# A change to a kernel

A Trainium2 kernel in Tile. Each change is traced through the code before it is run; then its result is given, and at the end why.

## The inputs

From the reference program:

~~~python
D_MODEL = 1024
BATCH = 1
SEQ = 1024
DEPTH = 2
N_EVEN = (DEPTH + 1) // 2
N_ODD = DEPTH // 2
ALPHA = (2.0 * DEPTH) ** 0.25
BETA = (8.0 * DEPTH) ** -0.25
LN_EPS = 1e-5
CONV_DIM = D_MODEL // 2
CONV_WIDTH = 31
SGU_DIM = D_MODEL // 2
SGU_GROUPS = 4
SGU_GROUP_DIM = SGU_DIM // SGU_GROUPS
CHUNK = 128
AB_IN = 2 * CONV_DIM + 2 * SGU_DIM
AB_MIX = CONV_DIM + SGU_DIM
RWKV_HEAD = 64
RWKV_HEADS = D_MODEL // RWKV_HEAD
DECAY_LORA = 64
AAA_LORA = 64
GATE_LORA = 128
GN_EPS = 64e-5
FFN_HIDDEN = -(-8 * D_MODEL // (3 * 256)) * 256
kernel_name = 'hybrid_conv_sgu_rwkv7_deepnorm'
~~~

The reference program's inputs, by name, type and shape:

~~~text
x: float32 [1, 1024, 1024]
ab_w_in: float32 [1, 1024, 2048]
ab_b_in: float32 [1, 2048]
conv_w: float32 [1, 31, 1, 512]
conv_b: float32 [1, 512]
conv_norm_g: float32 [1, 512]
conv_norm_b: float32 [1, 512]
sgu_norm_g: float32 [1, 512]
sgu_norm_b: float32 [1, 512]
sgu_w: float32 [1, 4, 128, 128]
sgu_b: float32 [1, 4, 128]
ab_w_out: float32 [1, 1024, 1024]
ab_b_out: float32 [1, 1024]
rwkv_mu: float32 [1, 6, 1024]
rwkv_w_rkv: float32 [1, 3, 1024, 1024]
rwkv_w0: float32 [1, 1024]
rwkv_w_w1: float32 [1, 1024, 64]
rwkv_w_w2: float32 [1, 64, 1024]
rwkv_a0: float32 [1, 1024]
rwkv_a_w1: float32 [1, 1024, 64]
rwkv_a_w2: float32 [1, 64, 1024]
rwkv_g_w1: float32 [1, 1024, 128]
rwkv_g_w2: float32 [1, 128, 1024]
rwkv_k_k: float32 [1, 1024]
rwkv_k_a: float32 [1, 1024]
rwkv_r_k: float32 [1, 16, 64]
rwkv_ln_g: float32 [1, 1024]
rwkv_ln_b: float32 [1, 1024]
rwkv_w_out: float32 [1, 1024, 1024]
ffn_w_in: float32 [2, 1024, 5632]
ffn_w_out: float32 [2, 2816, 1024]
ln_mix_g: float32 [2, 1024]
ln_mix_b: float32 [2, 1024]
ln_ffn_g: float32 [2, 1024]
ln_ffn_b: float32 [2, 1024]
~~~

## The kernel

This version passes the check below. Parts that the changes do not touch are left out, as marked.

~~~python
from contextlib import ExitStack
import itertools
import math
import concourse.bass as bass
import concourse.tile as tile
from concourse import mybir
from concourse.masks import make_identity
F32 = mybir.dt.float32
F32R = mybir.dt.float32r
F16 = mybir.dt.float16
U8 = mybir.dt.uint8
U32 = mybir.dt.uint32
AF = mybir.ActivationFunctionType
ALU = mybir.AluOpType
PSUM = bass.MemoryType.PSUM
DRAM = bass.MemoryType.DRAM
P = 128
D = 1024
T = 1024
KT = 8
TH = 512
HID = 2816
NHT = HID // P
TAPS = 31
ALPHA = 4.0 ** 0.25
LN_EPS = 1e-5
GN_EPS = 64e-5
CDEC = math.exp(-0.5)
NH = 16
COLS = [("b_in", 12), ("conv_w", 4 * TAPS), ("conv_b", 4), ("cn_g", 4), ("cn_b", 4),
        ("mu", 48), ("w0", 8), ("a0", 8), ("k_k", 8), ("k_a", 8), ("r_k", 8),
        ("mix0_g", 8), ("mix0_b", 8), ("ffn0_g", 8), ("ffn0_b", 8), ("mix1_g", 8), ("mix1_b", 8)]
COFF = {}
_o = 0
for _n, _c in COLS:
    COFF[_n] = _o
    _o += _c
NCOLS = _o
ROWS = ["ab_b_out", "mix0_g", "mix0_b", "ffn0_g", "ffn0_b", "mix1_g", "mix1_b", "ffn1_g", "ffn1_b",
        "rln_g", "rln_b"]
HROWS = ["b_v", "sn_g", "sn_b", "sgu_b"]
class Ctx:
    pass
def f(ap):
    return ap.bitcast(F32)
SLOT = 1056
N_ARENA, N_W, N_RAW, N_T = 32, 8, 3, 6
NB_A, NB_B, NB_C = 3, 3, 2
GF = 2
HG = 4
INV = 1
ORDER = "ECIDPICPICEICPICDIPICICDPIPICICPI"
SCAN_EARLY = 26
CONV_DVE = ((0, 0), (1, 0), (2, 0), (3, 0), (3, 1))
CONV_POOL = ((0, 1), (1, 1), (2, 1))
PUMP = dict(dve=7, pool=3)
def build(tc, xT, xtok, w_ab, w_abv, w_abo, cols, rows, hrows, sguw, f_in, f_out, w_r, w_k, w_v, w_o,
          l_w1, l_a1, l_g1, l_w2, l_a2, l_g2, out, dbg=None):
    nc = tc.nc
    c = Ctx()
    c.tc, c.nc = tc, nc
    with ExitStack() as es:
        setup(c, es, cols, rows, hrows)
        dram = es.enter_context(tc.tile_pool(name="dram", bufs=1, space=DRAM))
        xres = dram.tile([T, D], F32, name="xres")
        scr = {n: dram.tile([8, P, 8, P], F32, name=f"scr_{n}") for n in ("R", "K", "KN", "KA", "SW")}
        scrv = dram.tile([T, D], F32, name="scr_v")
        scry = dram.tile([T, D], F32, name="scr_y")
        def show(n, tiles):
            if dbg is not None and n in dbg:
                for i, a in enumerate(tiles):
                    nc.sync.dma_start(dbg[n][i * P:(i + 1) * P, :], a)
        xs, acc = phase_a(c, xT, xtok, w_ab, w_abv, w_abo, sguw)
        show("a", acc)
        x1 = ffn(c, 0, xs, acc, f_in, f_out, "ffn0", fp32_out=True, spill=xres)
        if dbg is not None and "b" in dbg:
            nc.sync.dma_start(dbg["b"], xres)
        scan = phase_d(c, scr, scrv, scry, l_g2)
        phase_c(c, x1, scr, scrv, w_r, w_k, w_v, l_w1, l_a1, l_g1, l_w2, l_a2, scan)
        if dbg is not None and "R" in dbg:
            for n in scr:
                nc.sync.dma_start(dbg[n], scr[n])
            nc.sync.dma_start(dbg["V"], scrv)
        for _ in scan:
            pass
        if dbg is not None and "Y" in dbg:
            nc.sync.dma_start(dbg["Y"], scry)
        xs, acc = phase_e(c, scry, xres, w_o)
        show("e", acc)
        ffn(c, 1, xs, acc, f_in, f_out, "ffn1", final=out)
def setup(c, es, cols, rows, hrows):
    nc, tc = c.nc, c.tc
    const = es.enter_context(tc.tile_pool(name="const", bufs=1))
    c.pool = es.enter_context(tc.tile_pool(name="arena", bufs=1))
    c.psum = es.enter_context(tc.tile_pool(name="psum", bufs=1, space=PSUM))
    c.const = const
    colt = const.tile([P, NCOLS], F32, name="colt")
    nc.sync.dma_start(colt, cols)
    c.col = lambda n, i=0: colt[:, COFF[n] + i:COFF[n] + i + 1]
    c.colr = lambda n, i, k: colt[:, COFF[n] + i:COFF[n] + i + k]
    c.row = lambda n: rows[ROWS.index(n):ROWS.index(n) + 1, :]
    c.hrow = lambda n: hrows[HROWS.index(n):HROWS.index(n) + 1, :]
    c.ident = const.tile([P, P], F32, name="ident")
    make_identity(nc, c.ident)
    c.mhalf = const.tile([P, 64], F32, name="mhalf")
    nc.vector.memset(c.mhalf, -0.5)
def big(c, name, dtype=F32, cols=1024):
    t = c.pool.tile([P, SLOT * 4 // mybir.dt.size(dtype)], dtype, name=name, tag="big", bufs=N_ARENA)
    return t[:, 0:cols]
def tmp(c, name, dtype=F32):
    return c.pool.tile([P, 512], dtype, name=name, tag="t", bufs=N_T)
def small(c, shape, name, tag, bufs=4):
    return c.pool.tile(shape, F32, name=name, tag=tag, bufs=bufs)
def bank(c, which, name, shape=None, dtype=F32):
    return c.psum.tile(shape or [P, 512], dtype, name=name, tag="ps" + which,
                       bufs=dict(a=NB_A, b=NB_B, c=NB_C)[which])
def bcast_row(c, row_ap, n, name):
    t = c.pool.tile([P, 1024], F32, name=name, tag="row", bufs=2)
    c.nc.sync.dma_start(t[:, 0:n], row_ap[:, 0:n].to_broadcast([P, n]))
    return t
def raw_load(c, src, n=1024):
    raw = c.pool.tile([P, 1024], F32, name="wraw", tag="wraw", bufs=N_RAW)
    c.nc.sync.dma_start(raw[:, 0:n], src)
    return raw
def load_unit(c, src, arena=False, lo_eng=None):
    nc = c.nc
    raw = raw_load(c, src)
    if arena:
        hi, lo = big(c, "whi", F32R), big(c, "wlo", F32R)
    else:
        hi = c.pool.tile([P, 1024], F32R, name="whi", tag="w", bufs=N_W)
        lo = c.pool.tile([P, 1024], F32R, name="wlo", tag="w", bufs=N_W)
    nc.scalar.copy(hi, raw)
    (lo_eng or nc.vector).tensor_tensor(lo, raw, f(hi), op=ALU.subtract)
    return hi, lo
def split(c, hi, lo, src, on_act=True, eng=None):
    nc = c.nc
    if on_act:
        nc.scalar.copy(hi, src)
    else:
        nc.vector.tensor_copy(hi, src)
    return (eng or nc.vector).tensor_tensor(lo, src, f(hi), op=ALU.subtract)
def pace(c, ins):
    c.tc.add_manual_dep(ins.ins, c.last_mm.ins.name, mybir.DependencyInfo(
        mybir.DependencyClass.NoSync, mybir.DependencyReason.SCHED_ONLY), reason="pace")
    return ins
def act_half(c, name):
    r = []
    for q in range(4):
        hi = big(c, f"{name}h", F32R).rearrange("p (k t) -> p k t", k=2)
        lo = big(c, f"{name}l", F32R).rearrange("p (k t) -> p k t", k=2)
        r.append((hi, lo))
    return r
def mm3(c, ps, lhs, rhs, start, stop, ls, rs):
    nc = c.nc
    (ah, al), (bh, bl) = lhs, rhs
    nc.tensor.matmul(ps, ls(ah), rs(bh), start=start, stop=False)
    nc.tensor.matmul(ps, ls(ah), rs(bl), start=False, stop=False)
    c.last_mm = nc.tensor.matmul(ps, ls(al), rs(bh), start=False, stop=stop)
def proj_T(c, ps, unit, xs, m=P):
    for k in range(KT):
        mm3(c, ps, unit, xs[k // 2], k == 0, k == KT - 1, lambda w: w[:, k * m:(k + 1) * m],
            lambda a: a[:, k % 2, 0:TH])
def proj_tok(c, ps, units, xs, t, turn=None):
    for k in range(KT):
        mm3(c, ps, xs[k // 2], units[k // 2], k == 0, k == KT - 1, lambda a: a[:, k % 2, t * P:(t + 1) * P],
            lambda w: w[:, (k % 2) * 512:(k % 2) * 512 + 512])
        if turn:
            turn(k)
def norm_stats(c, n):
    return small(c, [P, n // 512, 6], "bst", f"bst{n // 512}")
def norm(c, dst, src, n, st=None):
    nc = c.nc
    if st is None:
        st = norm_stats(c, n)
        for i in range(n // 512):
            nc.vector.bn_stats(st[:, i, :], src[:, i * 512:(i + 1) * 512])
    mv = small(c, [P, 2], "bmv", "bmv")
    nc.vector.bn_aggr(mv, st)
    ve = small(c, [P, 1], "ve", "ve")
    nc.vector.tensor_scalar_add(ve, mv[:, 1:2], LN_EPS)
    r = small(c, [P, 1], "rstd", "rstd")
    nc.gpsimd.tensor_tensor(r, ve, c.mhalf[:, 0:1], op=ALU.pow)
    if dst is None:
        return mv[:, 0:1], r
    nb = small(c, [P, 1], "nb", "nb")
    nc.vector.scalar_tensor_tensor(nb, mv[:, 0:1], -1.0, r, op0=ALU.mult, op1=ALU.mult)
    nc.scalar.activation(dst, src, AF.Identity, bias=nb, scale=r)
def ln_to_T(c, acc, tt, gname, g_row, b_row, dest, fp32_out=False, st=None):
    nc = c.nc
    norm(c, acc, acc, D, st)
    h, col = tt // 4, (tt % 4) * P
    for q in range(2):
        pt = bank(c, "b", "pt", [P, 4, P])
        for j in range(4):
            nc.tensor.transpose(pt[:, j, :], acc[:, (q * 4 + j) * P:(q * 4 + j + 1) * P], c.ident)
        if not fp32_out:
            tm = tmp(c, "lntmp").rearrange("p (j t) -> p j t", j=4)
        for j in range(4):
            k = q * 4 + j
            d = dest[h][k // 2][:, k % 2, col:col + P] if fp32_out else tm[:, j, :]
            if j % 2 == 0:
                nc.vector.tensor_scalar(d, pt[:, j, :], c.col(gname + "_g", k), c.col(gname + "_b", k),
                                        op0=ALU.mult, op1=ALU.add)
            else:
                nc.scalar.activation(d, pt[:, j, :], AF.Identity, bias=c.col(gname + "_b", k),
                                     scale=c.col(gname + "_g", k))
        if not fp32_out:
            for e in range(2):
                hi, lo = dest[h][q * 2 + e]
                split(c, hi[:, :, col:col + P], lo[:, :, col:col + P], tm[:, 2 * e:2 * e + 2, :])
    nc.gpsimd.tensor_tensor(acc, acc, g_row, op=ALU.mult)
    nc.gpsimd.tensor_tensor(acc, acc, b_row, op=ALU.add)
def ln_rows(c, name):
    return bcast_row(c, c.row(name + "_g"), D, "g_row"), bcast_row(c, c.row(name + "_b"), D, "b_row")
def phase_a(c, xT, xtok, w_ab, w_abv, w_abo, sguw):
    nc = c.nc
    xs = []
    def load_x(h):
        xh = act_half(c, "x")
        for q in range(4):
            raw = raw_load(c, xT[h, :, q * 1024:(q + 1) * 1024])
            rv = raw.rearrange("p (k t) -> p k t", k=2)
            split(c, xh[q][0], xh[q][1], rv)
        xs.append(xh)
    yin = [None] * 4
    consts = {}
    def load_consts():
        ca, cb, cc = big(c, "ca"), big(c, "cb"), big(c, "cc")
        for d, n in ((ca[:, 0:512], "b_v"), (ca[:, 512:], "sn_g"), (cb[:, 0:512], "sn_b"), (cb[:, 512:], "sgu_b")):
            nc.sync.dma_start(d, c.hrow(n).to_broadcast([P, 512]))
            consts[n] = d
        wsT = cc[:, 0:512].rearrange("p (g t) -> p g t", g=4)
        nc.sync.dma_start(wsT, sguw)
        nc.gpsimd.affine_select(wsT, wsT, pattern=[[0, 4], [1, P]], compare_op=ALU.is_ge, fill=0.0, base=0,
                                channel_multiplier=-1)
        consts["wsT"] = wsT
    yz, acc = [None, None], [None] * 8
    queue, co = {}, []
    def pump(n=None):
        for k, g in list(queue.items()):
            for _ in range(n or PUMP[k]):
                if next(g, "end") == "end":
                    del queue[k]
                    break
    ready = set()
    done = {(j, h): False for j in range(4) for h in range(2)}
    def drain(h):
        while not all(done[j, h] for j in range(4)):
            pump(1)
    def in_proj():
        for j in range(4):
            wv, wg = load_unit(c, w_ab[j]), load_unit(c, w_ab[4 + j])
            if j == 0:
                load_x(1)
                load_consts()
            for h in range(2):
                pv = bank(c, "a", "pv")
                proj_T(c, pv, wv, xs[h])
                pump()
                pg = bank(c, "a", "pg")
                proj_T(c, pg, wg, xs[h])
                sg = tmp(c, "sg")
                nc.scalar.activation(sg, pg, AF.Sigmoid, bias=c.col("b_in", 4 + j))
                if j == h == 0:
                    co.extend([[big(c, "co").rearrange("p (k t) -> p k t", k=2) for _ in range(2)] for _ in range(2)])
                    queue.update(dve=conv_dve(), pool=conv_pool())
                if h == 0:
                    yin[j] = big(c, "yin", cols=30 + T)
                    nc.vector.memset(yin[j][:, 0:30], 0.0)
                nc.vector.scalar_tensor_tensor(yin[j][:, 30 + h * TH:30 + (h + 1) * TH], pv, c.col("b_in", j), sg,
                                               op0=ALU.add, op1=ALU.mult)
                ready.add((j, h))
                pump()
        u = [[big(c, "u").rearrange("p (k t) -> p k t", k=2) for _ in range(2)] for _ in range(2)]
        for j in range(4):
            wu = load_unit(c, w_ab[8 + j])
            for h in range(2):
                pu = bank(c, "a", "pu")
                proj_T(c, pu, wu, xs[h])
                nc.scalar.activation(u[h][j // 2][:, j % 2, :], pu, AF.Gelu_apprx_tanh, bias=c.col("b_in", 8 + j))
                pump()
        return u
    def v_proj(tt, units, v):
        p = bank(c, "a", "pvv")
        proj_tok(c, p, units, xs[tt // 4], tt % 4)
        v[tt] = tmp(c, "v")
        nc.vector.tensor_tensor(v[tt], p, consts["b_v"], op=ALU.add)
        nc.scalar.activation(v[tt], v[tt], AF.Gelu_apprx_tanh)
        mean, r = norm(c, None, v[tt], 512)
        nc.vector.scalar_tensor_tensor(v[tt], v[tt], mean, consts["sn_g"], op0=ALU.subtract, op1=ALU.mult)
        nc.vector.scalar_tensor_tensor(v[tt], v[tt], r, consts["sn_b"], op0=ALU.mult, op1=ALU.add)
    def v_mix(tt, v, u):
        h, t = tt // 4, tt % 4
        p = bank(c, "c", "psv", [P, 4, P])
        for g in range(4):
            nc.tensor.matmul(p[:, g, :], v[tt][:, g * P:(g + 1) * P], consts["wsT"][:, g, :], start=True, stop=True)
        z = tmp(c, "z").rearrange("p (g t) -> p g t", g=4)
        nc.vector.tensor_tensor(z, p, consts["sgu_b"].rearrange("p (g t) -> p g t", g=4), op=ALU.add)
        for e in range(2):
            ut = u[h][e][:, :, t * P:(t + 1) * P]
            nc.vector.tensor_tensor(ut, z[:, 2 * e:2 * e + 2, :], ut, op=ALU.mult)
        if t == 3:
            for e in range(2):
                split(c, yz[h][2 + e][0], yz[h][2 + e][1], u[h][e])
    def taps(j, h):
        return (co[h][j // 2][:, j % 2, :], lambda i: yin[j][:, h * TH + i:h * TH + i + TH],
                lambda i: c.col("conv_w", j * TAPS + i), c.col("conv_b", j))
    def conv_dve():
        for j, h in CONV_DVE:
            while (j, h) not in ready:
                yield
            o, src, w, b = taps(j, h)
            pace(c, nc.vector.tensor_scalar(o, src(0), w(0), b, op0=ALU.mult, op1=ALU.add))
            for i in range(1, TAPS):
                yield
                pace(c, nc.vector.scalar_tensor_tensor(o, src(i), w(i), o, op0=ALU.mult, op1=ALU.add))
            done[j, h] = True
            yield
    def conv_pool():
        ring = Ring(c, "ctap", 512, 2)
        for j, h in CONV_POOL:
            while (j, h) not in ready:
                yield
            o, src, w, b = taps(j, h)
            pace(c, nc.scalar.activation(o, src(0), AF.Identity, bias=b, scale=w(0)))
            for i in range(1, TAPS):
                yield
                t_ = ring()
                pace(c, nc.scalar.activation(t_, src(i), AF.Copy, scale=w(i)))
                nc.gpsimd.tensor_tensor(o, t_, o, op=ALU.add)
            done[j, h] = True
            yield
    def conv_norm(tt, yn):
        h, t = tt // 4, tt % 4
        pt = bank(c, "b", "ct", [P, 4, P])
        for j in range(4):
            nc.tensor.transpose(pt[:, j, :], co[h][j // 2][:, j % 2, t * P:(t + 1) * P], c.ident)
        yn[tt] = tmp(c, "yn")
        norm(c, yn[tt], pt.rearrange("p j t -> p (j t)"), 512)
    def conv_act(tt, yn):
        h, t = tt // 4, tt % 4
        p2 = bank(c, "b", "ct2", [P, 4, P])
        for j in range(4):
            nc.tensor.transpose(p2[:, j, :], yn[tt][:, j * P:(j + 1) * P], c.ident)
        ys = tmp(c, "ys").rearrange("p (j t) -> p j t", j=4)
        for j in range(4):
            nc.scalar.activation(ys[:, j, :], p2[:, j, :], AF.Silu, bias=c.col("cn_b", j), scale=c.col("cn_g", j))
        if t == 0:
            yz[h] = act_half(c, "yz")
        for e in range(2):
            hi, lo = yz[h][e]
            split(c, hi[:, :, t * P:(t + 1) * P], lo[:, :, t * P:(t + 1) * P], ys[:, 2 * e:2 * e + 2, :])
    xn = [None, None]
    load_x(0)
    c.scan = scan_const(c)
    u = in_proj()
    units = [load_unit(c, w_abv[q]) for q in range(4)]
    v, yn = {}, {}
    for tt in range(9):
        if tt < 8:
            v_proj(tt, units, v)
            pump()
        if tt == 0 or tt == 4:
            drain(tt // 4)
        if tt > 0:
            conv_act(tt - 1, yn)
            v_mix(tt - 1, v, u)
        if tt < 8:
            conv_norm(tt, yn)
    bo = [tmp(c, "bo_row") for _ in range(2)]
    for n in range(2):
        nc.sync.dma_start(bo[n], c.row("ab_b_out")[:, n * 512:(n + 1) * 512].to_broadcast([P, 512]))
    units = [load_unit(c, w_abo[q], arena=q < 4) for q in (4, 5, 6, 7, 0, 1, 2, 3)]
    rows_ = ln_rows(c, "mix0")
    def out_proj(tt):
        h, t = tt // 4, tt % 4
        a = acc[tt] = big(c, "acc")
        raw = raw_load(c, xtok[tt * P:(tt + 1) * P, :])
        nc.scalar.activation(a, raw, AF.Copy, scale=ALPHA)
        for n in range(2):
            s = slice(n * 512, (n + 1) * 512)
            nc.gpsimd.tensor_tensor(a[:, s], a[:, s], bo[n], op=ALU.add)
        for n in range(2):
            s = slice(n * 512, (n + 1) * 512)
            p = bank(c, "a", "po")
            for i, q in enumerate((4, 5, 6, 7, 0, 1, 2, 3)):
                mm3(c, p, yz[h][q // 2], units[i], i == 0, i == 7, lambda y: y[:, q % 2, t * P:(t + 1) * P],
                    lambda w: w[:, s])
            nc.vector.tensor_tensor(a[:, s], a[:, s], p, op=ALU.add)
    for tt in range(8):
        out_proj(tt)
        if tt % 4 == 3:
            xn[tt // 4] = act_half(c, "xm")
        if tt >= 4:
            ln_to_T(c, acc[tt - 4], tt - 4, "mix0", rows_[0], rows_[1], xn)
    for tt in range(4, 8):
        ln_to_T(c, acc[tt], tt, "mix0", rows_[0], rows_[1], xn)
    return xn, acc
def ffn(c, layer, xs, acc, f_in, f_out, lnname, fp32_out=False, final=None, spill=None):
    nc = c.nc
    g_row, b_row = ln_rows(c, lnname)
    def up(js):
        us = {}
        for j in js:
            us[j] = [load_unit(c, f_in[layer, 2 * j + e]) for e in range(2)]
            hs[j] = (big(c, "hh", F32R), big(c, "hl", F32R))
        if len(js) > 1 and js[0] == 0:
            order = [(j, h) for h in range(2) for j in js]
        else:
            order = [(j, h) for j in js for h in range(2)]
        for j, h in order:
            pp = []
            for u in us[j]:
                p = bank(c, "a", "pu")
                proj_T(c, p, u, xs[h])
                pp.append(p)
            sg = tmp(c, "sg")
            nc.scalar.activation(sg, pp[0], AF.Silu)
            nc.vector.tensor_tensor(sg, pp[1], sg, op=ALU.mult)
            split(c, hs[j][0][:, h * TH:(h + 1) * TH], hs[j][1][:, h * TH:(h + 1) * TH], sg)
    dest = []
    def down(js, hs, first, last):
        units = [load_unit(c, f_out[layer, j]) for j in js]
        for tt in range(8):
            a = acc[tt]
            if last:
                st[tt] = norm_stats(c, D)
            for n in range(2):
                p = bank(c, "bc"[n], "pd")
                for i in range(len(js)):
                    mm3(c, p, hs[i], units[i], i == 0, i == len(js) - 1,
                        lambda y: y[:, tt * P:(tt + 1) * P], lambda w: w[:, n * 512:(n + 1) * 512])
                an = a[:, n * 512:(n + 1) * 512]
                nc.vector.scalar_tensor_tensor(an, an, ALPHA if first else 1.0, p, op0=ALU.mult, op1=ALU.add)
                if last:
                    nc.vector.bn_stats(st[tt][:, n, :], an)
            if last and final is not None:
                ln_out(tt)
            elif last and tt > 0:
                ln(tt - 1)
        if last and final is None:
            ln(7)
    st = [None] * 8
    def ln_out(tt):
        a, rows_ = acc[tt], slice(tt * P, (tt + 1) * P)
        if tt in (0, 2, 4):
            norm(c, a, a, D, st[tt])
            nc.gpsimd.tensor_tensor(a, a, g_row, op=ALU.mult)
            nc.gpsimd.tensor_tensor(a, a, b_row, op=ALU.add)
            nc.sync.dma_start(final[rows_, :], a)
            return
        mean, r = norm(c, None, a, D, st[tt])
        for n in range(2):
            s = slice(n * 512, (n + 1) * 512)
            nc.vector.scalar_tensor_tensor(a[:, s], a[:, s], mean, g_row[:, s], op0=ALU.subtract, op1=ALU.mult)
            nc.vector.scalar_tensor_tensor(a[:, s], a[:, s], r, b_row[:, s], op0=ALU.mult, op1=ALU.add)
            (nc.sync if n else nc.scalar).dma_start(final[rows_, s], a[:, s])
    def ln(tt):
        a = acc[tt]
        if tt % 4 == 0:
            dest.append([big(c, "x1").rearrange("p (k t) -> p k t", k=2) for _ in range(4)] if fp32_out
                        else act_half(c, "xf"))
        ln_to_T(c, a, tt, lnname, g_row, b_row, dest, fp32_out=fp32_out, st=st[tt])
        if spill is not None:
            nc.sync.dma_start(spill[tt * P:(tt + 1) * P, :], a)
    hs = {}
    groups = [list(range(i, i + GF)) for i in range(0, NHT, GF)]
    up(groups[0])
    for g, pg in zip(groups[1:], groups[:-2]):
        for i in g:
            up([i])
        down(pg, [hs[i] for i in pg], pg[0] == 0, False)
    for i in groups[-1]:
        up([i])
    g = groups[-2] + groups[-1]
    down(g, [hs[i] for i in g], False, True)
    return dest
def phase_c(c, x1, scr, scrv, w_r, w_k, w_v, l_w1, l_a1, l_g1, l_w2, l_a2, scan):
    nc = c.nc
    sel2 = c.scan.sel2
    ghid = c.ghid = [big(c, f"ghid{i}", F32R) for i in range(2)]
    def spill(n, k, h, src):
        dst = scr[n][4 * h:4 * h + 4, :, k, :].rearrange("c p t -> p c t")
        nc.sync.dma_start(dst, src.rearrange("p (c t) -> p c t", c=4))
    def mix_steps(h, i, r):
        x = x1[h]
        for k in range(KT):
            if k % 2 == 0:
                r.append((big(c, "xih", F32R).rearrange("p (k t) -> p k t", k=2),
                          big(c, "xil", F32R).rearrange("p (k t) -> p k t", k=2)))
            xk = x[k // 2][:, k % 2, :]
            xx = tmp(c, "xx")
            nc.gpsimd.tensor_tensor(xx[:, 1:TH], xk[:, 0:TH - 1], xk[:, 1:TH], op=ALU.subtract)
            if h == 0:
                nc.vector.tensor_scalar_mul(xx[:, 0:1], xk[:, 0:1], -1.0)
            else:
                nc.vector.tensor_tensor(xx[:, 0:1], c.xlast[:, k:k + 1], xk[:, 0:1], op=ALU.subtract)
            t_ = tmp(c, "xit")
            nc.vector.scalar_tensor_tensor(t_, xx, c.col("mu", i * 8 + k), xk, op0=ALU.mult, op1=ALU.add)
            hi, lo = r[k // 2]
            split(c, hi[:, k % 2, :], lo[:, k % 2, :], t_)
            yield
    pending = []
    def start(h, i):
        r = []
        pending.append(mix_steps(h, i, r))
        return r
    def step(n=1):
        for _ in range(n):
            if pending and next(pending[0], "end") == "end":
                pending.pop(0)
    def flush():
        while pending:
            step()
    def lora1(xi, src, m, func, hi=None, lo=None):
        u = load_unit(c, src)
        p = bank(c, "c", "pl")
        proj_T(c, p[0:m, :], u, xi, m)
        t_ = tmp(c, "l1")
        if func is None:
            nc.scalar.copy(t_[0:m, :], p[0:m, :])
        else:
            nc.scalar.activation(t_[0:m, :], p[0:m, :], func)
        if hi is None:
            hi, lo = tmp(c, "l1h", F32R)[0:m, :], tmp(c, "l1l", F32R)[0:m, :]
        split(c, hi, lo, t_[0:m, :])
        return hi, lo
    def lora2(u, hid, k):
        p = bank(c, "c", "pl")
        mm3(c, p, u, hid, True, True, lambda w: w[0:64, k * P:(k + 1) * P], lambda a: a)
        return p
    def do_w(h, xi):
        hw = lora1(xi, l_w1, 64, AF.Tanh)
        uw = load_unit(c, l_w2)
        for k in range(KT):
            p = lora2(uw, hw, k)
            sw = sp()
            nc.scalar.activation(sw, p, AF.Sigmoid, bias=c.col("w0", k))
            spill("SW", k, h, sw)
            step()
    def do_k(h, ha, xi):
        ua = load_unit(c, l_a2)
        for q in range(4):
            kk = big(c, "kk").rearrange("p (k t) -> p k t", k=2)
            aa = big(c, "aa").rearrange("p (k t) -> p k t", k=2)
            pn = bank(c, "b", "pn", [P, 4, 4])
            for e in range(2):
                k = 2 * q + e
                pa = lora2(ua, ha, k)
                nc.scalar.activation(aa[:, e, :], pa, AF.Sigmoid, bias=c.col("a0", k))
                p = bank(c, "a", "pk")
                proj_T(c, p, load_unit(c, w_k[k]), xi)
                nc.scalar.activation(kk[:, e, :], p, AF.Copy, scale=c.col("k_k", k))
                k2 = tmp(c, "k2")
                nc.scalar.activation(k2, kk[:, e, :], AF.Square)
                for t in range(4):
                    nc.tensor.matmul(pn[:, t, 2 * e:2 * e + 2], k2[:, t * P:(t + 1) * P], sel2, start=True,
                                     stop=True)
                ka = sp()
                nc.vector.tensor_scalar(ka, aa[:, e, :], -1.0, c.col("k_a", k), op0=ALU.add, op1=ALU.mult)
                nc.vector.scalar_tensor_tensor(ka, ka, 1.0, p, op0=ALU.add, op1=ALU.mult)
                spill("K", k, h, ka)
# ... lines 564 to 567 left out
            for e in range(2):
                k = 2 * q + e
                pb = bank(c, "b", "pb")
                rx = tmp(c, "rx")
                nc.scalar.copy(rx.rearrange("p (t h d) -> p t h d", t=4, h=2),
                               rn[:, :, 2 * e:2 * e + 2].unsqueeze(3).to_broadcast([P, 4, 2, 64]))
                for t in range(4):
                    nc.tensor.transpose(pb[:, t * P:(t + 1) * P], rx[:, t * P:(t + 1) * P], c.ident)
                kn = sp()
                nc.vector.tensor_tensor(kn, kk[:, e, :], pb, op=ALU.mult)
# ... lines 578 to 581 left out
    def do_r(h, xi):
        for k in range(KT):
            p = bank(c, "a", "pr")
            proj_T(c, p, load_unit(c, w_r[k]), xi)
            r = sp()
            nc.scalar.copy(r, p)
            spill("R", k, h, r)
            step()
    def do_v(h, xi, turn=None):
        for n in range(2):
            units = [load_unit(c, w_v[n, q]) for q in range(4)]
            for t in range(4):
                p = bank(c, "a", "pv")
                proj_tok(c, p, units, xi, t, turn)
                v = sp()
                nc.scalar.copy(v, p)
                tt = h * 4 + t
                nc.sync.dma_start(scrv[tt * P:(tt + 1) * P, n * 512:(n + 1) * 512], v)
                step()
    def do_g(h, xi):
        lora1(xi, l_g1, P, AF.Sigmoid, hi=ghid[0][:, h * TH:(h + 1) * TH], lo=ghid[1][:, h * TH:(h + 1) * TH])
# ... lines 603 to 611 left out
    for h in range(2):
# ... lines 613 to 621 left out
        if h == 0:
# ... lines 623 to 626 left out
            do_v(h, xv)
        else:
            xr = start(h, 0)
            do_g(h, xg)
# ... lines 631 to 634 left out
            turns = itertools.islice(scan, SCAN_EARLY)
            do_v(h, xv, lambda k: k % 2 and next(turns, None))
def level_view(ap, m, second):
    v = ap.rearrange("p h (b e m) -> p h b e m", e=2, m=m)
    return v[:, :, :, 1 if second else 0, :]
def scan_const(c):
    nc, const = c.nc, c.const
    s = Ctx()
    PR = HG // 2
    s.sel2 = const.tile([P, 2], F32, name="sel2")
    nc.gpsimd.memset(s.sel2, 1.0)
    nc.gpsimd.affine_select(s.sel2, s.sel2, pattern=[[-64, 2]], compare_op=ALU.is_ge, fill=0.0, base=0,
                            channel_multiplier=1)
    nc.gpsimd.affine_select(s.sel2, s.sel2, pattern=[[64, 2]], compare_op=ALU.is_ge, fill=0.0, base=63,
                            channel_multiplier=-1)
    s.ident16 = const.tile([P, P], F16, name="ident16")
    nc.vector.tensor_copy(s.ident16, c.ident)
    s.rst = const.tile([P, PR, P], F32, name="rst")
    nc.vector.memset(s.rst, 1.0)
    nc.vector.memset(s.rst[:, :, 0:1], 0.0)
    s.mA = const.tile([P, 4, P], U8, name="mA")
    mtmp = lambda n: c.pool.tile([P, 1024], F32, name="mtmp", tag="row", bufs=2)[:, 0:n]
    ta = mtmp(512).rearrange("p (a t) -> p a t", a=4)
    nc.gpsimd.memset(ta, 1.0)
    for i in range(4):
        nc.gpsimd.affine_select(ta[:, i, :], ta[:, i, :], pattern=[[1, P]], compare_op=ALU.is_ge, fill=0.0,
                                base=-(i % 2), channel_multiplier=-1)
    nc.vector.tensor_copy(s.mA, ta)
    s.mT, s.mTT = {}, {}
    m = 1
    while m < P:
        nb = P // (2 * m)
        for which in (0, 1):
            t_ = mtmp(P)
            nc.gpsimd.memset(t_, 1.0)
            v = t_.rearrange("p (b e m) -> p b e m", e=2, m=m)
            lo_, hi_ = (-m, 2 * m - 1) if which == 0 else (0, m - 1)
            nc.gpsimd.affine_select(v, v, pattern=[[-2 * m, nb], [0, 2], [0, m]], compare_op=ALU.is_ge,
                                    fill=0.0, base=lo_, channel_multiplier=1)
            nc.gpsimd.affine_select(v, v, pattern=[[2 * m, nb], [0, 2], [0, m]], compare_op=ALU.is_ge,
                                    fill=0.0, base=hi_, channel_multiplier=-1)
            nc.gpsimd.memset(v[:, :, 1 - which, :], 0.0)
            d = const.tile([P, HG, 64], U8, name=f"mk{m}_{which}")
            for hh in range(HG):
                nc.vector.tensor_copy(d[:, hh, :].rearrange("p (b m) -> p b m", m=m), v[:, :, which, :])
            (s.mTT if which else s.mT)[m] = d
        m *= 2
    s.rkb = const.tile([P, 8, 2], F32, name="rkb")
    nc.vector.memset(s.rkb, 0.0)
    nc.vector.tensor_copy(s.rkb[0:64, :, 0], c.colr("r_k", 0, 8)[0:64, :])
    nc.vector.tensor_copy(s.rkb[64:128, :, 1], c.colr("r_k", 0, 8)[64:128, :])
    s.bm = const.tile([P, PR, P], F32, name="bm")
    nc.vector.memset(s.bm, 0.0)
    nc.vector.memset(s.bm[0:64, :, 0:64], 1.0)
    nc.vector.memset(s.bm[64:128, :, 64:128], 1.0)
    return s
class Ring:
    def __init__(self, c, name, n, count, dtype=F32):
        self.bufs, self.i = [], 0
        per = SLOT * 4 // mybir.dt.size(dtype) // n
        while len(self.bufs) < count:
            t = big(c, name, dtype, cols=per * n)
            for k in range(min(per, count - len(self.bufs))):
                self.bufs.append(t[:, k * n:(k + 1) * n])
    def __call__(self):
        r = self.bufs[self.i % len(self.bufs)]
        self.i += 1
        return r
def phase_d(c, scr, scrv, scry, l_g2):
    nc, tc, sc = c.nc, c.tc, c.scan
    NG = NH // HG
    PR = HG // 2
    W = PR * P
    NA = INV + 2
    A4 = lambda a: a.rearrange("p (a t) -> p a t", a=4)
    A2 = lambda a: a.rearrange("p (a t) -> p a t", a=PR)
    AH = lambda a: a.rearrange("p (h t) -> p h t", h=HG)
    flat = lambda a: a.rearrange("p a b -> p (a b)")
    ghid, R1 = c.ghid, {}
    def rings(plan, n, dtype=F32):
        pool, at = Ring(c, plan[0][0], n, sum(k for _, k in plan), dtype).bufs, 0
        for name, k in plan:
            r = Ring.__new__(Ring)
            r.bufs, r.i = pool[at:at + k], 0
            at += k
            R1[name] = r
# ... lines 721 to 726 left out
    rings([("lt", 2), ("L", 2), ("Tm", 2), ("Tt", 2), ("G", 2)], HG * P, F16)
    at = [big(c, "AT") for _ in range(NA * HG // 2)]
    AT = [[A4(at[(b * HG + h) // 2][:, (h % 2) * 512:(h % 2) * 512 + 512]) for h in range(HG)] for b in range(NA)]
    for i, t_ in enumerate(at):
        (nc.vector if i % 2 else nc.gpsimd).memset(t_, 0.0)
        for e in range(2):
            nc.vector.tensor_scalar_mul(t_[:, e * 512 + P:e * 512 + 2 * P], c.ident, -1.0)
    for b in R1["G"].bufs:
        nc.gpsimd.memset(b, 0.0)
    S = [None] * NG
    fresh = [True]
    def keep(ins):
        if fresh[0]:
            pace(c, ins)
        fresh[0] = False
        c.last_mm = ins
    def mm(*a, **k):
        keep(nc.tensor.matmul(*a, **k))
    def tr(*a):
        keep(nc.tensor.transpose(*a))
    def load(n, ch, g):
        u = Ctx()
# ... lines 749 to 751 left out
        for pair in (("SW", "KN"), ("KA", "K"), ("R",)):
            t_ = tmp(c, "ld") if len(pair) > 1 else R1["R"]()
            for e, nm in enumerate(pair):
                d = A2(t_[:, e * W:(e + 1) * W])
                nc.sync.dma_start(d, scr[nm][ch, :, ks, :])
# ... lines 757 to 760 left out
    def cumulate(u):
# ... lines 762 to 768 left out
        u.dmid = small(c, [P, PR, 1], "dmid", "dmid", NG + 1)
        nc.scalar.activation(u.dmid, u.clx[:, :, 0:1], AF.Exp, scale=CDEC)
        u.dend = small(c, [P, PR, 1], "dend", "dend", NG + 2)
        nc.scalar.activation(u.dend, u.clx[:, :, 128:129], AF.Exp, scale=-CDEC)
        if ch > 0:
            u.dm = A2(R1["dm"]())
# ... lines 775 to 778 left out
    def decay(u):
        ld = u.ld
        E, Em = u.clx, A2(R1["Em"]())
        nc.scalar.activation(Em, u.clx[:, :, 1:129], AF.Exp, scale=CDEC)
        nc.scalar.activation(E[:, :, 0:129], u.clx[:, :, 0:129], AF.Exp, scale=-CDEC)
        u.ra = A2(R1["ra"]())
        u.kt, u.bt, u.rk = A2(R1["kt"]()), A2(R1["bt"]()), A2(R1["rk"]())
# ... lines 786 to 793 left out
    def scores(u):
        u.AT = AT[u.n % NA]
        u.lt = AH(R1["lt"]())
        for h in range(HG):
            rows = slice((h % 2) * 64, (h % 2) * 64 + 64)
            k = h // 2
            p = bank(c, "c", "pA", [P, 4, P])
            mm(flat(p[:, 0:2, :]), u.bt[rows, k, :], u.ra[rows, k, :], start=True, stop=True)
            mm(flat(p[:, 2:4, :]), u.kt[rows, k, :], u.ra[rows, k, :], start=True, stop=True)
            nc.vector.copy_predicated(u.AT[h], sc.mA, p)
            nc.scalar.copy(u.lt[:, h, :], u.AT[h][:, 1, :])
            yield
        pb = bank(c, "c", "pb")
        for k in range(PR):
            mm(pb[:, 2 * k:2 * k + 2], u.rk[:, k, :], sc.rkb[:, u.g * PR + k, :], start=True, stop=True)
        u.bon = small(c, [P, HG], "bon", "bon", NA)
        nc.vector.tensor_copy(u.bon, pb[:, 0:HG])
        yield
        for nm, src in (("ktm", u.kt), ("btm", u.bt)):
            p = bank(c, "c", "ptm", [P, PR, P])
            for k in range(PR):
                tr(p[:, k, :], src[:, k, :], c.ident)
            d = A2(R1[nm]())
            nc.scalar.copy(d, p)
# ... lines 818 to 827 left out
        nc.scalar.copy(u.L, p16)
        nc.vector.copy_predicated(level_view(u.Tt, 1, True), sc.mTT[1].unsqueeze(3), level_view(u.lt, 1, True))
        nc.vector.copy_predicated(level_view(u.Tm, 1, False), sc.mT[1].unsqueeze(3), level_view(u.L, 1, False))
        yield
    def inverse(u):
        L, Tm, Tt = u.L, u.Tm, u.Tt
        v4 = lambda a, m: a.rearrange("p h (b m) -> p h b m", m=m)
        for m in (2, 4, 8, 16, 32, 64):
            G = AH(R1["G"]())
            pX = bank(c, "b", "pX", [P, 2, HG, 64])
            pg, pt = pX[:, 0], pX[:, 1]
            for h in range(HG):
                mm(pg[:, h, :], L[:, h, :], level_view(Tt, m, True)[:, h], start=True, stop=True)
            nc.scalar.copy(level_view(G, m, True), v4(pg, m))
            if m == 64:
                u.TT = AH(R1["TT"]())
                nc.scalar.copy(u.TT, Tt)
            yield
            for h in range(HG):
                mm(pt[:, h, :], Tm[:, h, :], level_view(G, m, True)[:, h], start=True, stop=True)
            if m < 64:
                nc.vector.copy_predicated(level_view(Tt, m, True), v4(sc.mTT[m], m), v4(pt, m))
# ... lines 850 to 856 left out
    def chain(u, nxt):
# ... lines 858 to 862 left out
        def add(name, p, l, r):
            mm(p, l, r, start=name not in begun, stop=False, skip_group_check=True)
            begun.add(name)
# ... lines 866 to 891 left out
        U = R1["U"]()
        nc.scalar.copy(U, p1)
        yield
        py = bank(c, "a", "py")[:, 0:W]
# ... lines 896 to 945 left out
    def through(gen):
        for _ in gen:
            pass
# ... lines 949 to 981 left out
    units = [[load_unit(c, w_o[n, q], arena=n == 1) for q in range(4)] for n in range(2)]
    acc, xn, ys = [None] * 8, [None, None], [None] * 8
    def get_y(tt):
        y = raw_load(c, scry[tt * P:(tt + 1) * P, :])
        yh = big(c, "yh", F32R).rearrange("p (k t) -> p k t", k=KT)
        yl = big(c, "yl", F32R).rearrange("p (k t) -> p k t", k=KT)
        for q in range(2):
            pt = bank(c, "b", "pt", [P, 4, P])
            for j in range(4):
                k = q * 4 + j
                nc.tensor.transpose(pt[:, j, :], y[:, k * P:(k + 1) * P], c.ident)
            split(c, yh[:, q * 4:q * 4 + 4, :], yl[:, q * 4:q * 4 + 4, :], pt)
        return yh, yl
    def mmh(tt, n):
        p = bank(c, "a", "po")
        for k in range(KT):
            mm3(c, p, ys[tt], units[n][k // 2], k == 0, k == KT - 1, lambda y_: y_[:, k, :],
                lambda w: w[:, (k % 2) * 512:(k % 2) * 512 + 512])
        an = acc[tt][:, n * 512:(n + 1) * 512]
        nc.vector.tensor_tensor(an, an, p, op=ALU.add)
    def load_acc(tt):
        acc[tt] = big(c, "acc")
        raw = raw_load(c, xres[tt * P:(tt + 1) * P, :])
        nc.gpsimd.tensor_scalar(acc[tt], raw, ALPHA, None, op0=ALU.mult)
    for h in range(2):
        ts = range(4 * h, 4 * h + 4)
        for tt in ts:
# ... lines 1009 to 1016 left out
        for tt in ts:
# ... lines 1018 to 1022 left out
def layout(i):
    import numpy as np
    A = lambda n: np.ascontiguousarray(np.asarray(i[n]))
# ... lines 1026 to 1029 left out
    def stat(w, n):
        return np.ascontiguousarray(w.reshape(KT, P, n, P).transpose(2, 1, 0, 3)).reshape(n, P, KT * P)
    def mov(w):
        return np.ascontiguousarray(w.reshape(4, 2, P, 512).transpose(0, 2, 1, 3)).reshape(4, P, 1024)
# ... lines 1034 to 1064 left out
    def l1(w):
        m = w.shape[1]
        t_ = w.reshape(KT, P, m).transpose(1, 0, 2).reshape(P, KT * m)
        return np.ascontiguousarray(np.concatenate([t_] * (1024 // (KT * m)), axis=1))
# ... lines 1069 to 1073 left out
def kernel(**inputs):
# ... lines 1075 to 1079 left out
    for n, a in layout(inputs).items():
        arrays[f"in_{n}_dram"] = a
        args[n] = nc.dram_tensor(f"in_{n}_dram", a.shape, mybir.dt.from_np(a.dtype), kind="ExternalInput").ap()
    args["out"] = nc.dram_tensor("out_0_dram", (T, D), F32, kind="ExternalOutput").ap()
# ... lines 1084 to 1088 left out
~~~

## The check

Each version is built for the chip and then run in the instruction-level simulator with its race detector on. The run must end, and the outputs must be finite and agree with the reference within bounds. A version can fail by a data race, a semaphore race, a deadlock, NaN or inf, wrong values, a read of memory that it has not written, or a refusal by the build. The simulator fills memory that was never written with NaN and refuses most reads of bytes that still belong to an earlier tile. Tile gives a tile its slot at its first write; tiles of one tag take their slots in the order in which the code first writes them, while other ready work may be reordered; a deadlock over slots is found when the kernel is built.

## Change 1, to the kernel above

~~~diff
--- before.py
+++ after.py
@@ -51,8 +51,8 @@
 INV = 1
 ORDER = "ECIDPICPICEICPICDIPICICDPIPICICPI"
 SCAN_EARLY = 26
-CONV_DVE = ((0, 0), (1, 0), (2, 0), (3, 0), (3, 1))
-CONV_POOL = ((0, 1), (1, 1), (2, 1))
+CONV_DVE = ((0, 0), (1, 0), (2, 0), (3, 0), (2, 1), (3, 1))
+CONV_POOL = ((0, 1), (1, 1))
 PUMP = dict(dve=7, pool=3)
 def build(tc, xT, xtok, w_ab, w_abv, w_abo, cols, rows, hrows, sguw, f_in, f_out, w_r, w_k, w_v, w_o,
           l_w1, l_a1, l_g1, l_w2, l_a2, l_g2, out, dbg=None):
@@ -169,7 +169,7 @@
             turn(k)
 def norm_stats(c, n):
     return small(c, [P, n // 512, 6], "bst", f"bst{n // 512}")
-def norm(c, dst, src, n, st=None):
+def norm(c, dst, src, n, st=None, shift=False):
     nc = c.nc
     if st is None:
         st = norm_stats(c, n)
@@ -181,10 +181,12 @@
     nc.vector.tensor_scalar_add(ve, mv[:, 1:2], LN_EPS)
     r = small(c, [P, 1], "rstd", "rstd")
     nc.gpsimd.tensor_tensor(r, ve, c.mhalf[:, 0:1], op=ALU.pow)
-    if dst is None:
+    if dst is None and not shift:
         return mv[:, 0:1], r
     nb = small(c, [P, 1], "nb", "nb")
     nc.vector.scalar_tensor_tensor(nb, mv[:, 0:1], -1.0, r, op0=ALU.mult, op1=ALU.mult)
+    if dst is None:
+        return nb, r
     nc.scalar.activation(dst, src, AF.Identity, bias=nb, scale=r)
 def ln_to_T(c, acc, tt, gname, g_row, b_row, dest, fp32_out=False, st=None):
     nc = c.nc
@@ -235,7 +237,7 @@
         nc.gpsimd.affine_select(wsT, wsT, pattern=[[0, 4], [1, P]], compare_op=ALU.is_ge, fill=0.0, base=0,
                                 channel_multiplier=-1)
         consts["wsT"] = wsT
-    yz, acc = [None, None], [None] * 8
+    acc = [None] * 8
     queue, co = {}, []
     def pump(n=None):
         for k, g in list(queue.items()):
@@ -272,15 +274,21 @@
                                                op0=ALU.add, op1=ALU.mult)
                 ready.add((j, h))
                 pump()
-        u = [[big(c, "u").rearrange("p (k t) -> p k t", k=2) for _ in range(2)] for _ in range(2)]
-        for j in range(4):
-            wu = load_unit(c, w_ab[8 + j])
+    def u_proj(j):
+        wu = load_unit(c, w_ab[8 + j])
+        for h in range(2):
+            pu = bank(c, "a", "pu")
+            proj_T(c, pu, wu, xs[h])
+            if j == h == 0:
+                v_mix(7, v)
+            g = tmp(c, "ug")
+            nc.scalar.activation(g, pu, AF.Gelu_apprx_tanh, bias=c.col("b_in", 8 + j))
+            z = u[h][j // 2][:, j % 2, :]
+            nc.vector.tensor_tensor(z, z, g, op=ALU.mult)
+            pump()
+        if j % 2 == 1:
             for h in range(2):
-                pu = bank(c, "a", "pu")
-                proj_T(c, pu, wu, xs[h])
-                nc.scalar.activation(u[h][j // 2][:, j % 2, :], pu, AF.Gelu_apprx_tanh, bias=c.col("b_in", 8 + j))
-                pump()
-        return u
+                split(c, yz[h][2 + j // 2][0], yz[h][2 + j // 2][1], u[h][j // 2])
     def v_proj(tt, units, v):
         p = bank(c, "a", "pvv")
         proj_tok(c, p, units, xs[tt // 4], tt % 4)
@@ -290,19 +298,15 @@
         mean, r = norm(c, None, v[tt], 512)
         nc.vector.scalar_tensor_tensor(v[tt], v[tt], mean, consts["sn_g"], op0=ALU.subtract, op1=ALU.mult)
         nc.vector.scalar_tensor_tensor(v[tt], v[tt], r, consts["sn_b"], op0=ALU.mult, op1=ALU.add)
-    def v_mix(tt, v, u):
+    def v_mix(tt, v):
         h, t = tt // 4, tt % 4
         p = bank(c, "c", "psv", [P, 4, P])
         for g in range(4):
             nc.tensor.matmul(p[:, g, :], v[tt][:, g * P:(g + 1) * P], consts["wsT"][:, g, :], start=True, stop=True)
-        z = tmp(c, "z").rearrange("p (g t) -> p g t", g=4)
-        nc.vector.tensor_tensor(z, p, consts["sgu_b"].rearrange("p (g t) -> p g t", g=4), op=ALU.add)
         for e in range(2):
-            ut = u[h][e][:, :, t * P:(t + 1) * P]
-            nc.vector.tensor_tensor(ut, z[:, 2 * e:2 * e + 2, :], ut, op=ALU.mult)
-        if t == 3:
-            for e in range(2):
-                split(c, yz[h][2 + e][0], yz[h][2 + e][1], u[h][e])
+            nc.vector.tensor_tensor(u[h][e][:, :, t * P:(t + 1) * P], p[:, 2 * e:2 * e + 2, :],
+                                    consts["sgu_b"].rearrange("p (g t) -> p g t", g=4)[:, 2 * e:2 * e + 2, :],
+                                    op=ALU.add)
     def taps(j, h):
         return (co[h][j // 2][:, j % 2, :], lambda i: yin[j][:, h * TH + i:h * TH + i + TH],
                 lambda i: c.col("conv_w", j * TAPS + i), c.col("conv_b", j))
@@ -331,47 +335,52 @@
                 nc.gpsimd.tensor_tensor(o, t_, o, op=ALU.add)
             done[j, h] = True
             yield
-    def conv_norm(tt, yn):
+    def conv_norm(tt):
         h, t = tt // 4, tt % 4
         pt = bank(c, "b", "ct", [P, 4, P])
         for j in range(4):
             nc.tensor.transpose(pt[:, j, :], co[h][j // 2][:, j % 2, t * P:(t + 1) * P], c.ident)
-        yn[tt] = tmp(c, "yn")
-        norm(c, yn[tt], pt.rearrange("p j t -> p (j t)"), 512)
-    def conv_act(tt, yn):
+        nb, r = norm(c, None, pt.rearrange("p j t -> p (j t)"), 512, shift=True)
+        for e in range(2):
+            nc.scalar.activation(co[h][e][:, :, t * P:(t + 1) * P], pt[:, 2 * e:2 * e + 2, :], AF.Identity, bias=nb,
+                                 scale=r)
+    def conv_act(tt):
         h, t = tt // 4, tt % 4
         p2 = bank(c, "b", "ct2", [P, 4, P])
         for j in range(4):
-            nc.tensor.transpose(p2[:, j, :], yn[tt][:, j * P:(j + 1) * P], c.ident)
+            nc.tensor.transpose(p2[:, j, :], co[h][j // 2][:, j % 2, t * P:(t + 1) * P], c.ident)
         ys = tmp(c, "ys").rearrange("p (j t) -> p j t", j=4)
         for j in range(4):
             nc.scalar.activation(ys[:, j, :], p2[:, j, :], AF.Silu, bias=c.col("cn_b", j), scale=c.col("cn_g", j))
-        if t == 0:
-            yz[h] = act_half(c, "yz")
         for e in range(2):
             hi, lo = yz[h][e]
             split(c, hi[:, :, t * P:(t + 1) * P], lo[:, :, t * P:(t + 1) * P], ys[:, 2 * e:2 * e + 2, :])
     xn = [None, None]
     load_x(0)
     c.scan = scan_const(c)
-    u = in_proj()
+    in_proj()
     units = [load_unit(c, w_abv[q]) for q in range(4)]
-    v, yn = {}, {}
-    for tt in range(9):
-        if tt < 8:
-            v_proj(tt, units, v)
-            pump()
-        if tt == 0 or tt == 4:
-            drain(tt // 4)
+    u = [[big(c, "u").rearrange("p (k t) -> p k t", k=2) for _ in range(2)] for _ in range(2)]
+    v = {}
+    for tt in range(8):
+        v_proj(tt, units, v)
+        pump()
         if tt > 0:
-            conv_act(tt - 1, yn)
-            v_mix(tt - 1, v, u)
-        if tt < 8:
-            conv_norm(tt, yn)
+            v_mix(tt - 1, v)
+    yz = [act_half(c, "yz") for _ in range(2)]
+    for j in range(4):
+        u_proj(j)
+        if j % 2 == 0:
+            drain(j // 2)
+            for t in range(4):
+                conv_norm(j * 2 + t)
+        else:
+            for t in range(4):
+                conv_act(j * 2 - 2 + t)
     bo = [tmp(c, "bo_row") for _ in range(2)]
     for n in range(2):
         nc.sync.dma_start(bo[n], c.row("ab_b_out")[:, n * 512:(n + 1) * 512].to_broadcast([P, 512]))
-    units = [load_unit(c, w_abo[q], arena=q < 4) for q in (4, 5, 6, 7, 0, 1, 2, 3)]
+    units = [load_unit(c, w_abo[q], arena=q >= 4) for q in range(8)]
     rows_ = ln_rows(c, "mix0")
     def out_proj(tt):
         h, t = tt // 4, tt % 4
@@ -384,8 +393,8 @@
         for n in range(2):
             s = slice(n * 512, (n + 1) * 512)
             p = bank(c, "a", "po")
-            for i, q in enumerate((4, 5, 6, 7, 0, 1, 2, 3)):
-                mm3(c, p, yz[h][q // 2], units[i], i == 0, i == 7, lambda y: y[:, q % 2, t * P:(t + 1) * P],
+            for q in range(8):
+                mm3(c, p, yz[h][q // 2], units[q], q == 0, q == 7, lambda y: y[:, q % 2, t * P:(t + 1) * P],
                     lambda w: w[:, s])
             nc.vector.tensor_tensor(a[:, s], a[:, s], p, op=ALU.add)
     for tt in range(8):
~~~

### Trace

1. The hunks, in order.
- (a) Conv block (2,1) moves from `CONV_POOL` to `CONV_DVE`. Touches `co[1][1]`, `yin[2]`, pump counts.
- (b) `norm` gains `shift`, returning `(nb, r)`. Tags `nb`, `rstd`.
- (c) The early `yz = [None, None]` is removed.
- (d) The u projection leaves `in_proj` as `u_proj(j)`. It writes `ug` (tag `t`), multiplies into `u`, splits into `yz[h][2 + j//2]`, calls `v_mix(7, v)`. Bank a, tag `w`.
- (e) `v_mix` writes `p + sgu_b` straight into `u`. Bank c.
- (f) `conv_norm` writes its result back into `co`; `conv_act` reads `co`. Bank b.
- (g) New driver order: `in_proj`, v loop, `yz`, then the j loop.
- (h) `w_abo` is loaded and summed as q = 0..7, `arena=q >= 4`.

2. Hunk (a): is every block still computed once, and when? DVE has (0,0), (1,0), (2,0), (3,0), (2,1), (3,1); Pool has (0,1), (1,1): all eight. A block costs 31 `next` calls (30 yields in the tap loop, one after `done`). `in_proj` pumps 16 times, the queue exists from pump 2, so DVE gets 15 × 7 = 105 calls. (1,0) is ready at pump 6 (28 calls spent, 31 needed), (2,0) at pump 10 (56, 62 needed), (3,0) at pump 14 (84, 93 needed), so none idles. The v loop adds 56, giving 161; `u_proj(0)` gives 175; `u_proj(1)` gives 189 against 186 needed. Pool starts at pump 4: 13 × 3 + 24 = 63 against 62. `drain(0)` and `drain(1)` therefore find `done` already true. Block (2,1) starts at call 125, after `ready.add((2, 1))`, and reads `yin[2][:, 512:1054]`, inside the 1054 columns.

3. Hunk (b): with `dst=None, shift=True` the first return is skipped, `nb = -mean * r` is formed, and `return nb, r` follows. `v_proj` and `ln_out` leave `shift` False and still get `(mean, r)`. Four `conv_norm` calls in a row take four `nb` and four `rstd` tiles with `bufs=4`, each released by its own activations.

4. Hunks (d), (e): who writes `u` before the first read? `v_mix(tt)` writes `u[tt//4][e][:, :, t*P:(t+1)*P]` for both e. The v loop calls it for tt − 1 = 0..6; `if j == h == 0: v_mix(7, v)` supplies the last. First read: j = 0, h = 0, `z = u[0][0][:, 0, :]`, filled by `v_mix(0..3)`. The first read of `u[1]` comes at h = 1, after `v_mix(7)`. Group g lands in `u[h][g//2][:, g%2]`, and `u_proj(j)` multiplies `u[h][j//2][:, j%2]` by the gelu of block 8 + j, the same product as `z * ut` before. The new add has one PSUM input (`p`) and one SBUF input. The Trainium skill, PSUM — Partial Sum Buffer, allows a VectorE instruction at most one PSUM tensor input, which this meets.

5. The splits: j = 1 writes `yz[h][2]` from `u[h][0]`, whose planes were multiplied at j = 0 and 1; j = 3 writes `yz[h][3]` from `u[h][1]`, multiplied at j = 2 and 3. Both h are covered.

6. Hunk (f): does the in-place write destroy unread data or mix layouts? `conv_norm(tt)` transposes `co[h][j//2][:, j%2, t*P:(t+1)*P]` into `pt[:, j, :]`, tokens on partitions. The activation writes `pt[:, 2e:2e+2, :]` into `co[h][e][:, :, t*P:(t+1)*P]`, so plane j returns to the block it came from, now token-major, with `nb` and `r` per token. It needs `r`, which needs `bn_stats` over all of `pt`, hence all four transposes; Tile also records the write-after-read on `co`. Other t use other columns. `conv_act` transposes the same slice back to channel-major for `cn_g`, `cn_b` column j. Shapes are [128, 2, 128] on both sides, fp32, ScalarE from PSUM to SBUF. The VectorE and ScalarE reads of `pt` are chained through `r`, so they never overlap in the bank.

7. Hunk (g), indices. j = 0: `drain(0)`, `conv_norm(0..3)`. j = 1: `conv_act(0..3)`. j = 2: `drain(1)`, `conv_norm(4..7)`. j = 3: `conv_act(4..7)`. No conv tap writes `co[h]` after its drain. `u` and `yz` are bound in `phase_a` before the closures run. All 16 `yz` tiles are fully written: `[h][0..1]` by four t each, `[h][2..3]` by step 5.

8. Can tag `big` (32 slots) run dry now that `xs` lives until `u_proj(3)`? Peak in the v loop: `xs` 16, `ca/cb/cc` 3, `co` 4, `yin` 4, `ctap` 1 (1056 // 512 = 2 buffers in one tile), `u` 4 = 32, exactly the limit. Slots are taken at first write, so `act_half(c, "yz")` costs nothing yet. By the end of `u_proj(1)`: `ca` ends at `v_proj(7)`, `cb` and `cc` at `v_mix(7)`, `ctap` and all four `yin` by step 2: 8 free, 24 held. The j = 1 splits take 4 (28) and free `u[0][0]`, `u[1][0]` (26). `conv_act(0)` takes 4 (30); after `conv_act(3)` `co[0]` goes (28). The j = 3 splits take 4 (32 at most, less once `xs` is released by the projections just before). `conv_act(4)` takes 4 with all 16 `xs` gone. None of the releasing instructions needs a later `big` slot. The `pace` edges tie taps to projection matmuls, which need only `xs`, `w` and bank a.

9. Tag `w` (8 slots): the four `w_abv` units fill it and end at `v_proj(7)`; `wu` for j = 0 follows and waits only on those matmuls. Hunk (h) puts q = 0..3 in `w`, 8 tiles, the last slots freed by `u_proj(3)`. q = 4..7 take 8 `big` tiles: `yz` 16 + 8 + `acc` 4 = 28 through tt = 3; then `yz[1]` 8 + 8 + `xn[0]` 8 + `acc` 8 = 32 at tt = 7, and `xn[1]` follows the release of `yz[1]` and the units.

10. Hunk (h), values: `yz[h][q//2][:, q%2]` meets `units[q] = w_abo[q]`, `start` at q = 0 and `stop` at q = 7, one group per `po` bank. Only the summation order changes.

11. Tag `t` (6 slots) and banks. `v[tt]` lives to `v_mix(tt)`, two at once; `ug` and `ys` die within their call; `bo` holds 2 later. Bank b (3): the fourth `ct` waits for the first one's activations, which wait on nothing later. `v_mix(7)` sits between the `pu` matmuls and their gelu but uses bank c, leaving `pu` untouched.

12. The left-out lines (`chain`, `decay`, `layout` and the rest) lie outside `phase_a`; the returned `xn, acc` keep their form.

13. Weighing. No fault was followed to a failure. The riskiest new access is the in-place write to `co` in `conv_norm`, closed by its dependence on `r` and by the matching slice `co[h][j // 2][:, j % 2, t * P:(t + 1) * P]` in `conv_act`. The tightest resource is the arena, touching 32 of 32 without exceeding it; a slot deadlock is the remaining risk if that count is off by one. The forecast is a pass.

Verdict before the run: it passes the check (chance of passing: 85 in 100).

### Result

The version passed the check.

## Why change 1 passed

A near version read memory that it had not written, or went out of bounds:

~~~text
RuntimeError: Attempt to read data for sbuf tensor u_997 (id: 126) accessed memory that's partially uninitialized
~~~

From that version to this one:

~~~diff
--- before.py
+++ after.py
@@ -280,4 +280,6 @@
             pu = bank(c, "a", "pu")
             proj_T(c, pu, wu, xs[h])
+            if j == h == 0:
+                v_mix(7, v)
             g = tmp(c, "ug")
             nc.scalar.activation(g, pu, AF.Gelu_apprx_tanh, bias=c.col("b_in", 8 + j))
@@ -369,6 +371,4 @@
     for j in range(4):
         u_proj(j)
-        if j == 0:
-            v_mix(7, v)
         if j % 2 == 0:
             drain(j // 2)
~~~

The fragile place is the read-modify-write of `u` in `u_proj`: `nc.vector.tensor_tensor(z, z, g, op=ALU.mult)` with `z = u[h][j // 2][:, j % 2, :]` reads all 512 columns. The rule comes from the code: after this change `v_mix` is the first writer of `u`, 128 columns per call, and the loop `if tt > 0: v_mix(tt - 1, v)` covers only 0..6. Columns 384:512 of `u[1][0]` and `u[1][1]` come from `v_mix(7, v)` alone.

The line `if j == h == 0: v_mix(7, v)` puts that write before the first read of `u[1]`, at j = 0, h = 1.

The near version called it under `if j == 0` after `u_proj(j)` returned. The multiply at h = 1 then read a slice with 384 columns written and 128 not, which fits "partially uninitialized". The message names only `u_997`; it is likely `u[1][0]`. Tile takes its dependencies from the order of the code, so the later write could not serve the earlier read. Without that refusal, `v_mix(7, v)` would overwrite those columns and drop the gelu factor of plane 0 for the last 128 tokens (not run).

The pass is the simulator's; a chip was not run.

The trace in hindsight. The forecast was right. Step 4 decided it: it listed the writers of `u` and placed the first read of `u[1]` "after `v_mix(7)`". Step 13 ranked the `co` write as riskiest; the near version broke at `u`.

Step 8 is false in "`yin` 4 … = 32, exactly the limit". In code order `yin[0]` is last read at Pool call 31, pump 14 of `in_proj`, before any `u` write. The v-loop peak is 16 + 3 + 4 + 3 + 1 + 4 = 31. The 32 of step 9 recounts correctly.

The result settles the slot-deadlock doubt of step 13: the kernel built. No step rested on left-out lines or a guess.

To carry over. When a change moves the first write of a tile into a loop that lags by one trip, find the call that supplies the last trip and check that it stands in the code before the first instruction reading any of the columns that this call writes.
